# A change to a kernel

A Trainium2 kernel in raw Bass. Each change is traced through the code before it is run; then its result is given, and at the end why.

## The inputs

From the reference program:

~~~python
D_MODEL = 2048
BATCH = 1
SEQ = 512
DEPTH = 1
D_MIX = D_MODEL
SSM_WIDTH = D_MIX // 2
SSM_GROUP = 16
SSM_GROUPS = SSM_WIDTH // SSM_GROUP
SSM_STATE = 64
SSM_CHUNK = 128
DIFF_WIDTH = D_MIX // 4
DIFF_HEADS = 4
DIFF_HEAD_DIM = DIFF_WIDTH // (2 * DIFF_HEADS)
DIFF_V_DIM = 2 * DIFF_HEAD_DIM
XATTN_WIDTH = D_MIX - SSM_WIDTH - DIFF_WIDTH
XATTN_HEADS = 4
XATTN_HEAD_DIM = XATTN_WIDTH // XATTN_HEADS
MEM_TOKENS = 256
ROPE_THETA = 10000.0
Q_BLOCK = 128
NORM_EPS = 1e-6
MASK_VALUE = -1e30
_first_inputs = first_inputs
_narrow_inputs = first_inputs
DEPTH_2 = 2
CTX_LEN = 256
GRID_W = 64
D_MIX_2 = D_MODEL
HEAD_DIM = 128
ATTN_W = D_MIX_2 // 2
N_HEADS = ATTN_W // HEAD_DIM
N_KV_HEADS = 2
GQA_GROUP = N_HEADS // N_KV_HEADS
KV_W = N_KV_HEADS * HEAD_DIM
POOL_W = D_MIX_2 // 4
POOL_WINDOWS = (2, 4, 8, 16)
POOL_GROUPS = len(POOL_WINDOWS)
POOL_GC = POOL_W // POOL_GROUPS
FOURIER_W = D_MIX_2 - ATTN_W - POOL_W
FOURIER_GROUPS = 4
OFF_Q = 0
OFF_K = OFF_Q + ATTN_W
def setup_inputs(seed=0):
    out = dict(first_inputs(seed))
    for name, value in second_inputs(seed + 1).items():
        if name != "x":
            out[name + "_2"] = value
    return out
def setup_inputs(seed=0):
    import zlib
    import numpy as np
    out = dict(_drawn_inputs(seed))
    spreads = {}
    factors = {'b_glu': 4.925,
     'c_2': 8.0,
     'ctx_2': 8.0,
     'c_ctx_2': 8.0,
     'ada_w_2': 8.0,
     'ada_b_2': 53.067,
     'norm_g_2': 8.0,
     'w_in_2': 8.0,
     'q_norm_g_2': 64.0,
     'k_norm_g_2': 64.0,
     'pool_w_2': 8.0,
     'pool_scale_2': 8.0,
     'fourier_w_2': 8.0,
     'w_out_2': 8.0,
     'final_norm_g_2': 7.946}
    for name, (base, spread) in spreads.items():
        noise = np.random.default_rng([zlib.crc32(name.encode()), seed]).standard_normal(out[name].shape)
        drawn = base * np.exp(spread * noise) if base else spread * noise
        out[name] = __import__('jax').numpy.asarray(drawn.astype(out[name].dtype))
    for name, factor in factors.items():
        out[name] = (out[name] * factor).astype(out[name].dtype)
    return out
~~~

## The kernel

This version passes the check below. Parts that the changes do not touch are left out, as marked.

~~~python
import math
from contextlib import ExitStack
import numpy as np
import concourse.bass as bass
from concourse import mybir
F32 = mybir.dt.float32
F32R = mybir.dt.float32r
I32 = mybir.dt.int32
ALU = mybir.AluOpType
ACT = mybir.ActivationFunctionType
AX = mybir.AxisListType
P = 128
D = 2048
KC = D // P
T = 512
CT = 256
W = T + CT
# ... lines 18 to 20 left out
SSM_TILES = 32
SSM_CH = 8
S_FINE, S_COARSE = 32, 16
# ... lines 24 to 26 left out
LAYERS = 2
HEADS2, KV2 = 8, 2
COLS = {}
NCOL = 0
# ... lines 31 to 34 left out
    COLS[_name] = NCOL
# ... lines 36 to 39 left out
        self.h, self.base = handle, CREDIT
    def at(self, n):
        return self.base + n
class Steps:
    def __init__(self, eng, count):
        self.eng, self.count = eng, count
        self.n = count.base
        self.steps = 0
        self.sem, self.now = count.h, self.n
    def step(self):
        self.n = self.n + 1
        self.steps += 1
        self.sem, self.now = self.count.h, self.n
        return self.sem
    def tell(self, count, n):
        self.sem, self.now = count.h, count.at(n)
        return self.sem
    def loop(self, times, body, lag=False, missing=0):
# ... lines 58 to 60 left out
        per = head * 4 // 3 if lag else head + missing
# ... lines 62 to 69 left out
        self.sem, self.now = self.count.h, self.n
    def end(self):
        self.count.base = self.n
def first(i):
    return isinstance(i, int) and i == 0
def row(ap, n):
    if isinstance(n, int):
        return ap[n]
    return ap[bass.ds(n, 1)].rearrange("a p n -> (a p) n")
def program(nc, cp, const, rope2, cn_sn, cs, invcnt, pos, x_in, mem_in, ctx_in, w_in, w_mem, w_glu,
            w_out, w_in2, w_out2, ada_w, ssm_b, ssm_c, pool_w, four_w, out):
    ctx = ExitStack()
    with ctx:
        def sb(name, shape, dt=F32):
            return ctx.enter_context(nc.sbuf_tensor(name, shape, dt))
        counts = []
        def count(name):
            counts.append(Count(ctx.enter_context(nc.semaphore(name))))
            return counts[-1]
        def dram(name, shape):
            return nc.dram_tensor(name, shape, F32, kind="Internal").ap()
        h_hi = sb("h_hi", [P, KC, W], F32R)
        h_lo = sb("h_lo", [P, KC, W], F32R)
        w_hi = sb("w_hi", [P, 2, D], F32R)
        w_lo = sb("w_lo", [P, 2, D], F32R)
        raw = sb("raw", [P, 4, D])
        xw = sb("xw", [P, KC * W])
        ident = sb("ident_sb", [P, P])
        rot = sb("rot_sb", [P, P])
        ones = sb("ones_sb", [P, P])
        cv = sb("cv", [P, NCOL])
        mods = sb("mods", [P, LAYERS, 48, 2])
        wide = sb("wide", [P, 3 * W])
# ... lines 103 to 109 stand in the diff
        acc_sq, rstd, tmp = (wide[:, i * W:(i + 1) * W] for i in range(3))
        psum = [ctx.enter_context(nc.psum_tensor(f"ps{i}", [P, 1024], F32)) for i in range(4)]
        def bank(i):
            return psum[i // 2][:, (i % 2) * 512:(i % 2 + 1) * 512]
        proj = dram("proj", [IN1, P, T])
        mkv = dram("mkv", [8, P, CT])
        ys = dram("ys", [SSM_CH, P, T])
        proj2 = dram("proj2", [IN2, P, W])
        resid = dram("resid", [KC, P, W])
# ... lines 119 to 125 stand in the diff
        loaded = [count(f"loaded{i}") for i in range(8)]
        stored = [count(f"stored{i}") for i in range(4)]
        raw_full = [count(f"raw_full{i}") for i in range(4)]
        hi_done, lo_done = count("hi_done"), count("lo_done")
        w_used = count("w_used")
        acc_free = count("acc_free")
        acc_free_v = count("acc_free_v")
        staged = count("staged")
        va, vp, vv = count("steps_act"), count("steps_pool"), count("steps_vec")
        sq_ready, sq_summed = count("sq_ready"), count("sq_summed")
        sum_ready, rms_ready = count("sum_ready"), count("rms_ready")
        scaled, hi_ready = count("scaled"), count("hi_ready")
# ... lines 138 to 143 stand in the diff
                               "o_ready", "o_read"))
        q_in, q_out = ([count(f"{n}{i}") for i in range(4)] for n in ("q_in", "q_out"))
        (rope_in, mix_in, sq_done, sums_done, root_done, qn_done, rot_done, rot_read, q_done, up_in, uf_in, cnt_in,
         pgate_in, fgate_in, pool_st, four_st, chan_done, y_copied, four_done, pooled, pool_done, p_tanh, f_tanh,
         pool_out, four_out, resid_in, resid_out, mixd_in, mixd_hi, mixd_lo) = (count(n) for n in (
# ... lines 149 to 156 left out
        m1, m2, m3, m4, m5, m6 = (count(f"stage{i}") for i in range(1, 7))
        def linear(iters, wslot, nk, h0, segs, per_slot=1, store=None, act_out=None, vec_out=None,
# ... lines 159 to 169 left out
            def loop(st, body, lag=False):
                if side:
                    for i in range(iters):
                        body(i)
                else:
                    st.loop(iters, body, lag=lag)
# ... lines 176 to 178 left out
            with nc.Block() as block:
                @block.sync
                def _(sp):
                    def body(i):
# ... lines 183 to 275 left out
                    def _(pool):
                        if prologue:
                            operand_low(pool, prologue)
                        if side:
                            side.gpsimd(pool)
# ... lines 281 to 323 left out
        def prime(sp, wslot):
            for n in range(4):
                sp.dma_start(raw[:, n, :], wslot(n)).then_inc(raw_full[n].h, 16)
# ... lines 327 to 344 left out
                def _(sp):
                    sp.wait_ge(four_st.h, four_st.at(32))
                    prime(sp, wslot)
                @block.scalar
                def _(act):
                    square_sums(act, None, arrived)
                    act.wait_ge(sq_summed.h, sq_summed.at(KC))
                    act.activation(tmp, psum[1][:, 0:W], ACT.Sqrt, bias=lam[:, 7:8], scale=1.0 / D).then_inc(rms_ready.h, 1)
                @block.tensor
                def _(pe):
                    square_sums(None, pe, None)
                @block.vector
                def _(dve):
                    dve.wait_ge(rms_ready.h, rms_ready.at(1))
                    dve.reciprocal(rstd, tmp)
# ... lines 360 to 368 left out
                def _(sp):
                    prime(sp, wslot)
                @block.tensor
                def _(pe):
                    for a, b in ((0, T), (T, W)):
                        ins = pe.matmul(psum[0][:, a:b], ones[:], acc_sq[:, a:b], start=True, stop=True)
                    ins.then_inc(sum_ready.h, 1)
                @block.scalar
                def _(act):
                    act.wait_ge(sum_ready.h, sum_ready.at(1))
                    act.activation(tmp, psum[0][:, 0:W], ACT.Sqrt, bias=lam[:, 7:8], scale=1.0 / D).then_inc(rms_ready.h, 1)
                @block.vector
                def _(dve):
                    dve.wait_ge(rms_ready.h, rms_ready.at(1))
                    dve.reciprocal(rstd, tmp)
# ... lines 384 to 421 left out
        def setup():
# ... lines 423 to 427 left out
                def _(sp):
                    for c in counts:
                        sp.sem_inc(c.h, CREDIT)
            with nc.Block() as block:
# ... lines 432 to 444 left out
                def _(dve):
# ... lines 446 to 449 left out
                    dve.wait_ge(m1.h, m1.at(48))
                    l = COLS["lam"]
                    dve.tensor_tensor(lam[:, 0:2], cv[:, l:l + 2], cv[:, l + 2:l + 4], ALU.mult).then_inc(st.step(), 1)
                    dve.wait_ge(st.sem, st.now)
                    dve.tensor_scalar(lam[:, 2:4], lam[:, 0:2], 1.0, None, ALU.mult).then_inc(m3.h, 1)
                    dve.wait_ge(m4.h, m4.at(1))
                    c0 = COLS["cond"]
# ... lines 457 to 463 stand in the diff
                    dve.tensor_scalar(lam[:, 6:7], lam[:, 6:7], LAMBDA_INIT, None, ALU.add).then_inc(st.step(), 1)
                    for name, n, f in (("b_glu", 8, 0.5), ("pool_scale", 8, 0.5), ("subln", 1, 0.5 * (1.0 - LAMBDA_INIT))):
                        a = COLS[name]
                        dve.tensor_scalar(cv[:, a:a + n], cv[:, a:a + n], f, None, ALU.mult).then_inc(st.step(), 1)
# ... lines 468 to 470 left out
                def _(act):
                    act.wait_ge(m1.h, m1.at(48))
                    c0 = COLS["cond"]
                    act.activation(ccol[:].rearrange("p k s -> p (k s)"), cv[:, c0:c0 + 32], ACT.Tanh, scale=0.5).then_inc(m4.h, 1)
# ... lines 475 to 500 left out
        class SsmPrepare:
# ... lines 502 to 507 left out
            def __init__(self):
                n = self.n
                at = [self.start]
                def take(size):
                    at[0] += size
                    return xw[:, at[0] - size:at[0]]
                self.v = {name: take(n) for name in self.names}
# ... lines 515 to 521 stand in the diff
                    sp.wait_ge(low_ready.h, low_ready.at(KC - KC // 4))
                    sp.wait_ge(low_ready_v.h, low_ready_v.at(KC // 4))
                    sp.dma_start(self.c_raw.rearrange("p t c h -> p (t c h)"), ssm_c).then_inc(m1.h, 16)
                if n == 7:
                    sp.wait_ge(m6.h, m6.at(1))
                    sp.dma_start(ssm_cz.rearrange("c p n -> p c n"),
                                 self.cz.rearrange("p t c n -> p (t c n)").rearrange("p (c n) -> p c n", c=SSM_CH)).then_inc(m5.h, 16)
                    sp.wait_ge(m4.h, m4.at(1))
                    sp.dma_start(ssm_e.rearrange("c p n -> p c n"),
                                 self.e_sb.rearrange("p t c n -> p (t c n)").rearrange("p (c n) -> p c n", c=SSM_CH)).then_inc(m5.h, 16)
                    sp.wait_ge(m5.h, m5.at(32))
            def scalar(self, act, n):
# ... lines 534 to 538 left out
                if n == 2:
                    act.wait_ge(m3.h, m3.at(1))
                    act.activation(ssm_r[:], v["lrdt"], ACT.Exp).then_inc(m2.h, 1)
# ... lines 542 to 545 left out
            def gpsimd(self, pool):
                st = Steps(pool, vp)
                n = self.n
                pool.wait_ge(m1.h, m1.at(16))
                pool.wait_ge(z_ready.h, z_ready.at(1))
                zrb, zib, nzb = (self.v[x].rearrange("p (t o) -> p t o", o=1).to_broadcast([P, n, 32]) for x in ("zr", "zi", "nzi"))
                x1, x2 = (b_.rearrange("p (t h) -> p t h", h=32) for b_ in self.cb)
                c_re, c_im = self.c_raw[:, :, 0, :], self.c_raw[:, :, 1, :]
                for q, (a, b) in enumerate(((zrb, zib), (nzb, zrb))):
                    pool.wait_ge(st.sem, st.now)
                    pool.tensor_tensor(x1, c_re, a, ALU.mult).then_inc(st.step(), 1)
# ... lines 557 to 562 stand in the diff
                two_pi = 2.0 * math.pi
                c1, c2 = 6.28125, 0.0019350051879882812
                c3 = two_pi - c1 - c2
                magic = 12582912.0
                a_re, a_im = (cv[:, COLS[x]:COLS[x] + n] for x in ("a_re", "a_im"))
                wr, wi, wr2, wi2, t1, t2 = (v[x] for x in ("wr", "wi", "wr2", "wi2", "t1", "t2"))
                def ts(out_, a, x1, x2, o1, o2=None):
                    dve.wait_ge(st.sem, st.now)
                    if o2 is None:
                        dve.tensor_scalar(out_, a, x1, None, o1).then_inc(st.step(), 1)
                    else:
                        dve.tensor_scalar(out_, a, x1, x2, o1, o2).then_inc(st.step(), 1)
                def tt(out_, a, b, op):
                    dve.wait_ge(st.sem, st.now)
                    dve.tensor_tensor(out_, a, b, op).then_inc(st.step(), 1)
# ... lines 578 to 622 left out
                def powers(lo, sizes):
                    size = S_FINE if lo == 0 else S_COARSE
                    er, ei = self.e_sb[:, :, 0, lo:lo + size], self.e_sb[:, :, 1, lo:lo + size]
                    for m in sizes:
# ... lines 627 to 632 left out
                        x1, x2 = (b[:, 0:n * m].rearrange("p (t m) -> p t m", m=m) for b in self.big)
# ... lines 634 to 658 left out
                if slot == 7:
                    powers(S_FINE, (4, 8))
                    dve.wait_ge(st.sem, st.now)
                    dve.tensor_scalar(stat[:, 20:21], lam[:, 7:8], 1.0, None, ALU.mult).then_inc(m4.h, 1)
                    dve.wait_ge(m4.h, m4.at(1))
# ... lines 664 to 905 stand in the diff
        class GluPrepare:
# ... lines 907 to 913 left out
            def sync(self, sp, c):
                if c < 8:
                    sp.dma_start(y_at[c], ys[c]).then_inc(loaded[c].h, 16)
                    sp.dma_start(g_at[c], proj[8 + c]).then_inc(loaded[c].h, 16)
                    sp.wait_ge(m4.h, m4.at(c - 1))
                    sp.dma_start(self.u[c % 2], proj[c]).then_inc(loaded[c].h, 16)
# ... lines 920 to 956 left out
            def end(self):
                for c in range(8):
                    loaded[c].base += 48
                for m in (m1, m2, m3, m4, m5, m6, tanh_g, silu_done):
                    m.base += 8
        def glu():
            sg = [xw[:, GLU_G + (8 + q) * T:GLU_G + (9 + q) * T] for q in range(2)]
            cos1, sin1, k_, ang = (wide[:, q * T:(q + 1) * T] for q in range(4))
            part = xw[:, GLU_G + 10 * T:GLU_G + 11 * T]
# ... lines 966 to 971 left out
                def _(sp):
                    sp.dma_start(k_.bitcast(I32), pos.to_broadcast([P, T])).then_inc(m4.h, 16)
# ... lines 974 to 1060 left out
        def attention(heads, group, units, nkeys, qcols, q_src, k_src, v_src, g_src, chunk0, then, mixed=False):
            nch = nkeys // P
            at = [0]
            def take(size):
                at[0] += size
                return xw[:, at[0] - size:at[0]]
# ... lines 1067 to 1260 left out
            def take(size):
                at[0] += size
                return xw[:, at[0] - size:at[0]]
# ... lines 1264 to 1543 left out
                def _(pe):
                    pe.matmul(bank(0), ones[:], acc_sq[:, 0:T], start=True, stop=True).then_inc(m3.h, 1)
                    square_sums(None, pe, None)
# ... lines 1547 to 1600 left out
            def take(size):
                at[0] += size
                return xw[:, at[0] - size:at[0]]
# ... lines 1604 to 1870 left out
                def _(pool):
                    operand_low(pool, prologue)
# ... lines 1873 to 1952 left out
        def final_norm():
            with nc.Block() as block:
                @block.tensor
                def _(pe):
                    pe.matmul(bank(0), ones[:], acc_sq[:, 0:T], start=True, stop=True).then_inc(m3.h, 1)
                @block.scalar
                def _(act):
                    act.wait_ge(m3.h, m3.at(1))
                    act.activation(tmp[:, 0:T], bank(0), ACT.Sqrt, bias=lam[:, 7:8], scale=1.0 / D).then_inc(m4.h, 1)
                @block.vector
                def _(dve):
# ... lines 1964 to 1967 left out
                    for k in range(KC):
                        x = xk[:, k, 0:T]
                        dve.scalar_tensor_tensor(x, x, col("final", k), rstd[:, 0:T], ALU.mult, ALU.mult).then_inc(m1.h, 1)
                    st.end()
                @block.sync
                def _(sp):
                    for q in range(4):
                        sp.wait_ge(m1.h, m1.at(4 * q + 4))
                        sp.dma_start(out[:, 4 * q:4 * q + 4, :], xk[:, 4 * q:4 * q + 4, 0:T]).then_inc(m2.h, 16)
                    sp.wait_ge(m2.h, m2.at(64))
        setup()
        first_stats(lambda n: row(w_in, n))
        ssm = SsmPrepare()
# ... lines 1981 to 1989 stand in the diff
        prep.end()
# ... lines 1991 to 2025 left out
def _constants():
    f = np.float32
    ident = np.eye(P, dtype=f)
# ... lines 2029 to 2125 left out
~~~

## The check

Each version is built for the chip and then run in the instruction-level simulator with its race detector on. The run must end, and the outputs must be finite and agree with the reference within bounds. A version can fail by a data race, a semaphore race, a deadlock, NaN or inf, wrong values, a read of memory that it has not written, or a refusal by the build. The simulator fills memory that was never written with NaN and refuses most reads of bytes that still belong to an earlier tile.

## Change 1, to the kernel above

~~~diff
--- before.py
+++ after.py
@@ -103,7 +103,7 @@
         ssm_r = sb("ssm_r", [P, SSM_TILES])
         lam = sb("lam_sb", [P, 8])
         ccol = sb("ccol", [P, KC, 2])
-        cst = sb("cst", [P, 4, 32])
+        cst = sb("cst", [P, KC, 32])
         stat = sb("stat", [P, 32])
         raw1 = raw[:].rearrange("p a n -> p (a n)")
         xk = xw[:].rearrange("p (k n) -> p k n", k=KC)
@@ -119,7 +119,7 @@
         mixd = dram("mixd", [8, P, W])
         four_m = dram("four_m", [LAYERS, P, 8 * P])
         ssm_e = dram("ssm_e", [SSM_CH, P, 4 * 2 * (S_FINE + S_COARSE)])
-        ssm_cz = dram("ssm_cz", [SSM_CH, P, 4 * 2 * 32])
+        ssm_cz = dram("ssm_cz", [SSM_CH, P, 4 * 3 * 32])
         def col(name, i=0):
             return cv[:, bass.ds(COLS[name] + i, 1)] if not isinstance(i, int) else \
                 cv[:, COLS[name] + i:COLS[name] + i + 1]
@@ -138,6 +138,7 @@
         e_ready, e_free = count("e_ready"), count("e_free")
         b_ready, b_read, x_ready, y_ready, y_out = (count(n) for n in
                                                     ("b_ready", "b_read", "x_ready", "y_ready", "y_out"))
+        pair_used, ada_copied, ada_turned, mods_done = (count(n) for n in ("pair_used", "ada_copied", "ada_turned", "mods_done"))
         c_ready, ada_used, ada_added = (count(n) for n in ("c_ready", "ada_used", "ada_added"))
         s_ready, neg_max, exp_done, p_ready, t_ready, t_out, o_ready, o_read = (
             count(n) for n in ("s_ready", "neg_max", "exp_done", "p_ready", "t_ready", "t_out",
@@ -457,7 +458,7 @@
                     cflat = ccol[:].rearrange("p k s -> p (k s)")
                     dve.scalar_tensor_tensor(cflat, cflat, 1.0, cv[:, c0:c0 + 32], ALU.add, ALU.mult).then_inc(st.step(), 1)
                     dve.wait_ge(st.sem, st.now)
-                    dve.tensor_scalar(cflat, cflat, 0.5, None, ALU.mult).then_inc(st.step(), 1)
+                    dve.tensor_scalar(cst[:, :, 0:2], ccol[:], 0.5, None, ALU.mult).then_inc(st.step(), 1)
                     dve.wait_ge(m5.h, m5.at(1))
                     dve.tensor_tensor(lam[:, 6:7], lam[:, 4:5], lam[:, 5:6], ALU.subtract).then_inc(st.step(), 1)
                     dve.wait_ge(st.sem, st.now)
@@ -515,7 +516,7 @@
                 self.e_sb = take(n * 2 * (S_FINE + S_COARSE)).rearrange("p (t c n) -> p t c n", t=n, c=2)
                 self.big = [take(n * 16) for _ in range(2)]
                 self.c_raw = take(n * 64).rearrange("p (t c h) -> p t c h", t=n, c=2)
-                self.cz = take(n * 64).rearrange("p (t c h) -> p t c h", t=n, c=2)
+                self.cz = take(n * 96).rearrange("p (t c h) -> p t c h", t=n, c=3)
                 self.cb = [wide[:, q * 1024:(q + 1) * 1024] for q in range(2)]
             def sync(self, sp, n):
                 if n == 0:
@@ -557,6 +558,8 @@
                     pool.tensor_tensor(x2, c_im, b, ALU.mult).then_inc(st.step(), 1)
                     pool.wait_ge(st.sem, st.now)
                     pool.tensor_tensor(self.cz[:, :, q, :], x1, x2, ALU.subtract).then_inc(st.tell(m6, 1) if q else st.step(), 1)
+                    if q == 0:
+                        pool.tensor_tensor(self.cz[:, :, 2, :], x2, x1, ALU.subtract).then_inc(st.step(), 1)
                 st.end()
             def vector(self, st, slot):
                 v, n, dve = self.v, self.n, st.eng
@@ -664,242 +667,241 @@
             def end(self):
                 for m, value in ((m1, 16), (m2, 4), (m3, 3), (m4, 1), (m5, 32), (m6, 1), (z_ready, 1)):
                     m.base += value
-        def ssm_half(l):
+        def ssm_and_conditions(then):
+            slots, chunks = SSM_TILES, SSM_CH
             at = [0]
             def take(size):
                 at[0] += size
                 return xw[:, at[0] - size:at[0]]
             ee = [[take(T) for _ in range(2)] for _ in range(2)]
-            gt = [take(T) for _ in range(4)]
-            t = [take(T) for _ in range(6)]
-            xr, xi, u = take(T), take(T), take(T)
+            gt = [take(T) for _ in range(3)]
+            t = [take(T) for _ in range(4)]
+            part = [[take(T) for _ in range(4)] for _ in range(2)]
+            u = take(T)
             b_sb = take(4 * 2 * P).rearrange("p (j c s) -> p j c s", j=4, c=2)
-            cz = take(4 * 2 * 32).rearrange("p (j c h) -> p j c h", j=4, c=2)
+            cz = take(4 * 3 * 32).rearrange("p (j c h) -> p j c h", j=4, c=3)
             e_sb = take(4 * 2 * (S_FINE + S_COARSE)).rearrange("p (j c n) -> p j c n", j=4, c=2)
-            yst = take(T)
-            stg = [take(T) for _ in range(2)]
-            ada_acc = wide[:, 0:3 * T]
-            acc = [bank(0), bank(1)]
-            b_ps = [bank(2), bank(3)]
-            y_ps = bank(4)
-            ada_ps = [bank(5), bank(6), bank(7)]
-            block0 = 8 + 16 * l
+            ada_sb, yst = wide[:, 0:T], wide[:, T:2 * T]
+            stg = [wide[:, 2 * T:3 * T], wide[:, 3 * T:4 * T]]
+            acc, y_ps = bank(0), bank(1)
+            b_ps = [[bank(2), bank(3)], [bank(4), bank(5)]]
+            ada_ps = [bank(6), bank(7)]
+            block0 = 8
+            per = 3
+            full_at = [(KC * (z + 1) - 1) // per for z in range(3 * LAYERS)]
             with nc.Block() as block:
                 @block.sync
                 def _(sp):
-                    def body(i):
-                        sp.wait_ge(b_ready.h, b_ready.at(4 * i))
-                        sp.dma_start(b_sb.rearrange("p j c s -> p (j c s)"), row(ssm_b, i + 4 * l)).then_inc(loaded[0].h, 16)
-                        sp.dma_start(u, row(proj, i + 4 * l)).then_inc(loaded[0].h, 16)
-                        sp.wait_ge(e_ready.h, e_ready.at(4 * i))
-                        sp.dma_start(e_sb.rearrange("p j c n -> p (j c n)"), row(ssm_e, i + 4 * l)).then_inc(loaded[1].h, 16)
-                        for j in range(4):
-                            n = 4 * i + j
-                            if j == 1:
-                                sp.wait_ge(y_ready.h, y_ready.at(4 * i))
-                                sp.dma_start(cz.rearrange("p j c h -> p (j c h)"), row(ssm_cz, i + 4 * l)).then_inc(loaded[2].h, 16)
-                            sp.wait_ge(hi_done.h, hi_done.at(n))
-                            sp.wait_ge(lo_done.h, lo_done.at(n))
-                            sp.dma_start(raw[:, 0, :], row(w_in, n + block0)).then_inc(raw_full[0].h, 16)
-                            for r in range(3):
-                                sp.wait_ge(ada_used.h, ada_used.at(3 * n - 2 + r))
-                                sp.dma_start(raw[:, 1 + r, :], ada_w[l, r](n)).then_inc(raw_full[1 + r].h, 16)
-                            if not (first(i) and j < 2):
-                                sp.wait_ge(staged.h, staged.at(n - 1))
-                                sp.dma_start(row(proj, n - 2 + block0), stg[j % 2]).then_inc(stored[j % 2].h, 16)
-                            if j == 0 and not first(i):
-                                sp.wait_ge(y_out.h, y_out.at(i))
-                                sp.dma_start(row(ys, i - 1 + 4 * l), yst).then_inc(stored[2].h, 16)
-                    Steps(sp, vp).loop(4, body)
-                    for n in (14, 15):
+                    for n in range(slots):
+                        i, j = divmod(n, 4)
+                        if j == 0:
+                            sp.wait_ge(b_ready.h, b_ready.at(2 * i))
+                            sp.dma_start(b_sb.rearrange("p j c s -> p (j c s)"), ssm_b[i]).then_inc(loaded[0].h, 16)
+                            sp.dma_start(u, proj[i]).then_inc(loaded[0].h, 16)
+                            sp.wait_ge(e_ready.h, e_ready.at(4 * i))
+                            sp.dma_start(e_sb.rearrange("p j c n -> p (j c n)"), ssm_e[i]).then_inc(loaded[1].h, 16)
+                        sp.wait_ge(hi_done.h, hi_done.at(n))
+                        sp.wait_ge(lo_done.h, lo_done.at(n))
+                        sp.dma_start(raw[:, 0, :], w_in[n + block0]).then_inc(raw_full[0].h, 16)
+                        for r in range(per):
+                            m = per * n + r
+                            l, z, k = m // (3 * KC), m // KC % 3, m % KC
+                            sp.wait_ge(ada_used.h, ada_used.at(m - 2))
+                            sp.dma_start(raw[:, 1 + r, :], ada_w[l, z](k)).then_inc(raw_full[1 + r].h, 16)
+                        if j == 1:
+                            sp.wait_ge(pair_used.h, pair_used.at(2 * i))
+                            sp.dma_start(cz.rearrange("p j c h -> p (j c h)"), ssm_cz[i]).then_inc(loaded[2].h, 16)
+                        if n >= 2:
+                            sp.wait_ge(staged.h, staged.at(n - 1))
+                            sp.dma_start(proj[n - 2 + block0], stg[n % 2]).then_inc(stored[n % 2].h, 16)
+                        if j == 1 and i:
+                            sp.wait_ge(y_out.h, y_out.at(i))
+                            sp.dma_start(ys[i - 1], yst).then_inc(stored[2].h, 16)
+                    for r in range(4):
+                        if r == 0:
+                            sp.wait_ge(hi_done.h, hi_done.at(slots))
+                            sp.wait_ge(lo_done.h, lo_done.at(slots))
+                        else:
+                            sp.wait_ge(ada_used.h, ada_used.at(per * (slots - 1) + r))
+                        sp.dma_start(raw[:, r, :], then(r)).then_inc(raw_full[r].h, 16)
+                    for n in (slots - 2, slots - 1):
                         sp.wait_ge(staged.h, staged.at(n + 1))
-                        sp.dma_start(row(proj, n + block0), stg[n % 2]).then_inc(stored[n % 2].h, 16)
-                    sp.wait_ge(y_out.h, y_out.at(4))
-                    sp.dma_start(row(ys, 3 + 4 * l), yst).then_inc(stored[2].h, 16)
-                    sp.wait_ge(stored[0].h, stored[0].at(16 * 8))
-                    sp.wait_ge(stored[1].h, stored[1].at(16 * 8))
-                    sp.wait_ge(stored[2].h, stored[2].at(16 * 4))
+                        sp.dma_start(proj[n + block0], stg[n % 2]).then_inc(stored[n % 2].h, 16)
+                    sp.wait_ge(y_out.h, y_out.at(chunks))
+                    sp.dma_start(ys[chunks - 1], yst).then_inc(stored[2].h, 16)
+                    for q in range(2):
+                        sp.wait_ge(stored[q].h, stored[q].at(16 * slots // 2))
+                    sp.wait_ge(stored[2].h, stored[2].at(16 * chunks))
                 @block.gpsimd
                 def _(pool):
                     st = Steps(pool, vp)
-                    def body(i):
-                        pool.wait_ge(loaded[1].h, loaded[1].at(16 * (i + 1)))
-                        for j in range(4):
-                            n = 4 * i + j
-                            pool.wait_ge(e_free.h, e_free.at(n - 1))
-                            f_re, f_im = (e_sb[:, j, c, 0:S_FINE].rearrange("p (o s) -> p o s", o=1)
-                                          .to_broadcast([P, S_COARSE, S_FINE]) for c in range(2))
-                            c_re, c_im = (e_sb[:, j, c, S_FINE:].rearrange("p (s o) -> p s o", o=1)
-                                          .to_broadcast([P, S_COARSE, S_FINE]) for c in range(2))
-                            g_ = [x.rearrange("p (a b) -> p a b", b=S_FINE) for x in gt]
-                            pool.wait_ge(st.sem, st.now)
-                            for q, (a, b) in enumerate(((f_re, c_re), (f_im, c_im), (f_re, c_im), (f_im, c_re))):
-                                pool.tensor_tensor(g_[q], a, b, ALU.mult).then_inc(st.step(), 1)
-                            pool.wait_ge(st.sem, st.now)
-                            pool.tensor_tensor(ee[j % 2][0], gt[0], gt[1], ALU.subtract).then_inc(st.step(), 1)
-                            pool.wait_ge(st.sem, st.now)
-                            pool.tensor_tensor(ee[j % 2][1], gt[2], gt[3], ALU.add).then_inc(st.tell(e_ready, n + 1), 1)
-                    st.loop(4, body)
+                    for n in range(slots):
+                        i, j = divmod(n, 4)
+                        if j == 0:
+                            pool.wait_ge(loaded[1].h, loaded[1].at(16 * (i + 1)))
+                        f_re, f_im = (e_sb[:, j, c, 0:S_FINE].rearrange("p (o s) -> p o s", o=1)
+                                      .to_broadcast([P, S_COARSE, S_FINE]) for c in range(2))
+                        c_re, c_im = (e_sb[:, j, c, S_FINE:].rearrange("p (s o) -> p s o", o=1)
+                                      .to_broadcast([P, S_COARSE, S_FINE]) for c in range(2))
+                        g_ = [x.rearrange("p (a b) -> p a b", b=S_FINE) for x in gt]
+                        pool.wait_ge(st.sem, st.now)
+                        pool.tensor_tensor(g_[0], f_re, c_re, ALU.mult).then_inc(st.step(), 1)
+                        pool.tensor_tensor(g_[1], f_im, c_im, ALU.mult).then_inc(st.step(), 1)
+                        pool.wait_ge(st.sem, st.now)
+                        pool.tensor_tensor(g_[2], f_re, c_im, ALU.mult).then_inc(st.step(), 1)
+                        pool.wait_ge(x_ready.h, x_ready.at(n - 1))
+                        pool.tensor_tensor(ee[n % 2][0], gt[0], gt[1], ALU.subtract).then_inc(st.step(), 1)
+                        pool.wait_ge(st.sem, st.now)
+                        pool.tensor_tensor(g_[1], f_im, c_re, ALU.mult).then_inc(st.step(), 1)
+                        pool.wait_ge(st.sem, st.now)
+                        pool.tensor_tensor(ee[n % 2][1], gt[2], gt[1], ALU.add).then_inc(st.tell(e_ready, n + 1), 1)
                     st.end()
                 @block.scalar
                 def _(act):
-                    st = Steps(act, va)
-                    def body(i):
-                        act.wait_ge(ada_used.h, ada_used.at(12 * i))
-                        act.activation(cst[:, :, 0:2], ccol[:].rearrange("p k s -> p (k s)")[:, bass.ds(i * 8, 8)]
-                                       .rearrange("p (k s) -> p k s", s=2) if not isinstance(i, int) else
-                                       ccol[:, 4 * i:4 * i + 4, :], ACT.Copy).then_inc(c_ready.h, 1)
-                        for j in range(4):
-                            n = 4 * i + j
-                            act.wait_ge(raw_full[0].h, raw_full[0].at(16 * (n + 1)))
-                            act.wait_ge(w_used.h, w_used.at(n - 1))
-                            act.activation(w_hi[:, j % 2, :], raw[:, 0, :], ACT.Copy).then_inc(hi_done.h, 1)
-                            if not (first(i) and j == 0):
-                                out_(n - 1, (j - 1) % 2)
-                            if j == 0 and not first(i):
-                                y_copy(i - 1)
-                    def out_(n, par):
+                    def out_(n):
                         act.wait_ge(w_used.h, w_used.at(n + 1))
-                        if isinstance(n, int):
-                            act.wait_ge(stored[par].h, stored[par].at(16 * (n // 2)))
-                        else:
-                            act.wait_ge(stored[par].h, stored[par].at(8 * (n - par)))
-                        act.activation(stg[par], acc[par], ACT.Copy).then_inc(staged.h, 1)
+                        act.wait_ge(stored[n % 2].h, stored[n % 2].at(16 * (n // 2)))
+                        act.activation(stg[n % 2], acc, ACT.Copy).then_inc(staged.h, 1)
                     def y_copy(c):
-                        act.wait_ge(y_ready.h, y_ready.at(4 * c + 4))
+                        act.wait_ge(pair_used.h, pair_used.at(2 * c + 2))
                         act.wait_ge(stored[2].h, stored[2].at(16 * c))
                         act.activation(yst, y_ps, ACT.Copy).then_inc(y_out.h, 1)
-                    st.loop(4, body)
-                    out_(15, 1)
-                    y_copy(3)
-                    st.end()
+                    def ada_copy(z):
+                        act.wait_ge(ada_used.h, ada_used.at(KC * (z + 1)))
+                        act.wait_ge(ada_turned.h, ada_turned.at(z))
+                        act.activation(ada_sb, ada_ps[z % 2], ACT.Copy).then_inc(ada_copied.h, 1)
+                    for n in range(slots):
+                        i, j = divmod(n, 4)
+                        act.wait_ge(raw_full[0].h, raw_full[0].at(16 * (n + 1)))
+                        act.wait_ge(w_used.h, w_used.at(n - 1))
+                        act.activation(w_hi[:, n % 2, :], raw[:, 0, :], ACT.Copy).then_inc(hi_done.h, 1)
+                        if n - 1 in full_at:
+                            ada_copy(full_at.index(n - 1))
+                        if j == 1 and i:
+                            y_copy(i - 1)
+                        if n:
+                            out_(n - 1)
+                    ada_copy(3 * LAYERS - 1)
+                    out_(slots - 1)
+                    y_copy(chunks - 1)
                 @block.vector
                 def _(dve):
                     st = Steps(dve, vv)
-                    dve.memset(ada_acc, 0.0).then_inc(st.step(), 1)
-                    def body(i):
-                        for j in range(4):
-                            n = 4 * i + j
-                            dve.wait_ge(hi_done.h, hi_done.at(n + 1))
-                            dve.tensor_tensor(w_lo[:, j % 2, :], raw[:, 0, :], w_hi[:, j % 2, :].bitcast(F32),
-                                              ALU.subtract).then_inc(lo_done.h, 1)
-                            er, ei = ee[j % 2]
-                            dve.wait_ge(b_ready.h, b_ready.at(n + 1))
-                            dve.wait_ge(e_ready.h, e_ready.at(n + 1))
-                            dve.tensor_tensor(t[0], b_ps[0], er, ALU.mult).then_inc(st.step(), 1)
-                            dve.tensor_tensor(t[1], b_ps[1], ei, ALU.mult).then_inc(st.step(), 1)
-                            dve.tensor_tensor(t[2], b_ps[1], er, ALU.mult).then_inc(st.step(), 1)
-                            dve.tensor_tensor(t[3], b_ps[0], ei, ALU.mult).then_inc(st.tell(b_read, n + 1), 1)
+                    def conditions(z):
+                        l, r = divmod(z, 3)
+                        b0 = COLS["ada_b"] + 48 * l + 16 * r
+                        g0 = COLS["norm_g"] + 16 * l
+                        dve.wait_ge(ada_turned.h, ada_turned.at(z + 1))
+                        for s in range(2):
+                            m_ = mods[:, l, 16 * r:16 * r + 16, s].rearrange("p (q m) -> p q m", q=4)
+                            ins = dve.tensor_tensor(m_, ada_ps[z % 2].rearrange("p (m q z) -> p q m z", m=4, q=4)[:, :, :, s],
+                                                    cv[:, b0:b0 + 16].rearrange("p (q m) -> p q m", q=4), ALU.add)
+                            if s:
+                                ins.then_inc(mods_done.h, 1)
+                            else:
+                                ins.then_inc(st.step(), 1)
+                        if r == 1:
                             dve.wait_ge(st.sem, st.now)
-                            dve.tensor_tensor(t[4], t[0], t[1], ALU.add).then_inc(st.step(), 1)
-                            dve.tensor_tensor(t[5], t[2], t[3], ALU.subtract).then_inc(st.step(), 1)
-                            dve.wait_ge(st.sem, st.now)
-                            if j == 3:
-                                dve.wait_ge(ada_used.h, ada_used.at(12 * (i + 1)))
-                                for r in range(3):
-                                    ins = dve.tensor_tensor(ada_acc[:, r * T:(r + 1) * T], ada_acc[:, r * T:(r + 1) * T],
-                                                            ada_ps[r], ALU.add)
-                                    if r < 2:
-                                        ins.then_inc(st.step(), 1)
-                                    else:
-                                        ins.then_inc(st.tell(ada_added, i + 1), 1)
-                            mag = ssm_r[:, bass.ds(n + 16 * l, 1)] if not isinstance(n, int) else ssm_r[:, n + 16 * l:n + 16 * l + 1]
-                            dve.tensor_tensor_scan(t[0], mag.to_broadcast([P, T]), t[4], 0.0, ALU.mult, ALU.add).then_inc(st.step(), 1)
-                            dve.tensor_tensor_scan(t[1], mag.to_broadcast([P, T]), t[5], 0.0, ALU.mult, ALU.add).then_inc(st.step(), 1)
-                            dve.wait_ge(st.sem, st.now)
-                            dve.tensor_tensor(t[2], t[0], er, ALU.mult).then_inc(st.step(), 1)
-                            dve.tensor_tensor(t[3], t[1], ei, ALU.mult).then_inc(st.step(), 1)
-                            dve.tensor_tensor(t[4], t[0], ei, ALU.mult).then_inc(st.step(), 1)
-                            dve.tensor_tensor(t[5], t[1], er, ALU.mult).then_inc(st.tell(e_free, n + 1), 1)
-                            dve.wait_ge(st.sem, st.now)
-                            dve.wait_ge(y_ready.h, y_ready.at(n))
-                            dve.tensor_tensor(xr, t[2], t[3], ALU.subtract).then_inc(st.step(), 1)
-                            dve.tensor_tensor(xi, t[4], t[5], ALU.add).then_inc(st.tell(x_ready, n + 1), 1)
-                            dve.wait_ge(st.sem, st.now)
-                    st.loop(4, body)
+                            dve.wait_ge(mods_done.h, mods_done.at(z + 1))
+                            for s in range(2):
+                                m_ = mods[:, l, 16:32, s]
+                                dve.scalar_tensor_tensor(m_, m_, 1.0, cv[:, g0:g0 + 16], ALU.add, ALU.mult).then_inc(st.step(), 1)
+                    for n in range(slots):
+                        i, j = divmod(n, 4)
+                        dve.wait_ge(hi_done.h, hi_done.at(n + 1))
+                        dve.tensor_tensor(w_lo[:, n % 2, :], raw[:, 0, :], w_hi[:, n % 2, :].bitcast(F32),
+                                          ALU.subtract).then_inc(lo_done.h, 1)
+                        er, ei = ee[n % 2]
+                        b_re, b_im = b_ps[n % 2]
+                        p_ = part[n % 2]
+                        dve.wait_ge(b_ready.h, b_ready.at(n // 2 + 1))
+                        dve.wait_ge(e_ready.h, e_ready.at(n + 1))
+                        dve.wait_ge(st.sem, st.now)
+                        dve.tensor_tensor(t[0], b_re, er, ALU.mult).then_inc(st.step(), 1)
+                        dve.tensor_tensor(t[1], b_im, ei, ALU.mult).then_inc(st.step(), 1)
+                        dve.tensor_tensor(t[2], b_im, er, ALU.mult).then_inc(st.step(), 1)
+                        dve.tensor_tensor(t[3], b_re, ei, ALU.mult).then_inc(st.tell(b_read, n + 1), 1)
+                        dve.wait_ge(st.sem, st.now)
+                        dve.tensor_tensor(t[0], t[0], t[1], ALU.add).then_inc(st.step(), 1)
+                        dve.tensor_tensor(t[2], t[2], t[3], ALU.subtract).then_inc(st.step(), 1)
+                        dve.wait_ge(st.sem, st.now)
+                        mag = ssm_r[:, n:n + 1]
+                        dve.tensor_tensor_scan(t[1], mag.to_broadcast([P, T]), t[0], 0.0, ALU.mult, ALU.add).then_inc(st.step(), 1)
+                        dve.tensor_tensor_scan(t[3], mag.to_broadcast([P, T]), t[2], 0.0, ALU.mult, ALU.add).then_inc(st.step(), 1)
+                        dve.wait_ge(st.sem, st.now)
+                        dve.wait_ge(pair_used.h, pair_used.at(n // 2))
+                        dve.tensor_tensor(p_[0], t[1], er, ALU.mult).then_inc(st.step(), 1)
+                        dve.tensor_tensor(p_[1], t[3], ei, ALU.mult).then_inc(st.step(), 1)
+                        dve.tensor_tensor(p_[2], t[1], ei, ALU.mult).then_inc(st.step(), 1)
+                        dve.tensor_tensor(p_[3], t[3], er, ALU.mult).then_inc(x_ready.h, 1)
+                        dve.wait_ge(st.sem, st.now)
+                        dve.wait_ge(x_ready.h, x_ready.at(n + 1))
+                        if n - 1 in full_at:
+                            conditions(full_at.index(n - 1))
+                    conditions(3 * LAYERS - 1)
+                    dve.wait_ge(st.sem, st.now)
                     st.end()
                 @block.tensor
                 def _(pe):
-                    def state_out(c, j, m):
-                        pe.wait_ge(x_ready.h, x_ready.at(m + 1))
+                    def state_out(m):
+                        c, j = divmod(m, 4)
+                        pe.wait_ge(x_ready.h, x_ready.at(m + 2))
                         pe.wait_ge(loaded[2].h, loaded[2].at(16 * (c + 1)))
                         if j == 0:
                             pe.wait_ge(y_out.h, y_out.at(c))
-                        yq = y_ps[32 * j:32 * j + 32, :]
-                        pe.matmul(yq, cz[:, j, 0, :], xr, start=True, stop=False)
-                        pe.matmul(yq, cz[:, j, 1, :], xi, start=False, stop=True).then_inc(y_ready.h, 1)
-                    def body(i):
-                        for j in range(4):
-                            n = 4 * i + j
-                            if j == 0:
-                                pe.wait_ge(c_ready.h, c_ready.at(i + 1))
-                                pe.wait_ge(ada_added.h, ada_added.at(i))
-                            for r in range(3):
-                                pe.wait_ge(raw_full[1 + r].h, raw_full[1 + r].at(16 * (n + 1)))
-                                for q in range(4):
-                                    ins = pe.matmul(ada_ps[r][32 * q:32 * q + 32, :], cst[:, j, :],
-                                                    raw[:, 1 + r, q * T:(q + 1) * T], start=j == 0, stop=j == 3)
-                                ins.then_inc(ada_used.h, 1)
+                        for q, z in enumerate((0, 2, 1, 1)):
+                            for h in range(2):
+                                ins = pe.matmul(y_ps[32 * (j + h):32 * (j + h) + 32, :], cz[:, j + h, z, :], part[h][q],
+                                                start=q == 0, stop=q == 3)
+                        ins.then_inc(pair_used.h, 1)
+                    def turn(z):
+                        pe.wait_ge(ada_copied.h, ada_copied.at(z + 1))
+                        for m in range(4):
+                            ins = pe.transpose(ada_ps[z % 2][:, m * P:(m + 1) * P], ada_sb[:, m * P:(m + 1) * P], ident[:])
+                        ins.then_inc(ada_turned.h, 1)
+                    for n in range(slots):
+                        i, j = divmod(n, 4)
+                        if n % 2 == 0:
                             pe.wait_ge(loaded[0].h, loaded[0].at(32 * (i + 1)))
                             pe.wait_ge(b_read.h, b_read.at(n))
-                            pe.matmul(b_ps[0], b_sb[:, j, 0, :], u, start=True, stop=True)
-                            pe.matmul(b_ps[1], b_sb[:, j, 1, :], u, start=True, stop=True).then_inc(b_ready.h, 1)
-                            if j > 0:
-                                state_out(i, j - 1, n - 1)
-                            elif not first(i):
-                                state_out(i - 1, 3, n - 1)
-                            pe.wait_ge(lo_done.h, lo_done.at(n + 1))
-                            pe.wait_ge(staged.h, staged.at(n - 1))
-                            for k in range(KC):
-                                wh = w_hi[:, j % 2, k * P:(k + 1) * P]
-                                wl = w_lo[:, j % 2, k * P:(k + 1) * P]
-                                pe.matmul(acc[j % 2], wh, h_hi[:, k, 0:T], start=k == 0, stop=False)
-                                pe.matmul(acc[j % 2], wh, h_lo[:, k, 0:T], start=False, stop=False)
-                                ins = pe.matmul(acc[j % 2], wl, h_hi[:, k, 0:T], start=False, stop=k == KC - 1)
-                            ins.then_inc(w_used.h, 1)
-                    Steps(pe, vp).loop(4, body)
-                    state_out(3, 3, 15)
-            for s, v in ((loaded[0], 128), (loaded[1], 64), (loaded[2], 64), (b_ready, 16), (b_read, 16), (e_ready, 16),
-                         (e_free, 16), (x_ready, 16), (y_ready, 16), (y_out, 4), (c_ready, 4), (ada_used, 48),
-                         (ada_added, 4), (hi_done, 16), (lo_done, 16), (w_used, 16), (staged, 16), (stored[0], 128),
-                         (stored[1], 128), (stored[2], 64)):
+                            for c in range(2):
+                                for h in range(2):
+                                    g = 32 * (j + h)
+                                    ins = pe.matmul(b_ps[h][c], b_sb[g:g + 32, j + h, c, :], u[g:g + 32, :], start=True, stop=True)
+                            ins.then_inc(b_ready.h, 1)
+                        for r in range(per):
+                            m = per * n + r
+                            z, k = m // KC, m % KC
+                            pe.wait_ge(raw_full[1 + r].h, raw_full[1 + r].at(16 * (n + 1)))
+                            if k == 0:
+                                pe.wait_ge(mods_done.h, mods_done.at(z - 1))
+                            for q in range(4):
+                                ins = pe.matmul(ada_ps[z % 2][32 * q:32 * q + 32, :], cst[:, k, :],
+                                                raw[:, 1 + r, q * T:(q + 1) * T], start=k == 0, stop=k == KC - 1)
+                            ins.then_inc(ada_used.h, 1)
+                        if n - 1 in full_at:
+                            turn(full_at.index(n - 1))
+                        pe.wait_ge(lo_done.h, lo_done.at(n + 1))
+                        pe.wait_ge(staged.h, staged.at(n))
+                        for k in range(KC):
+                            if k == 4 and n >= 2 and n % 2 == 0:
+                                state_out(n - 2)
+                            wh = w_hi[:, n % 2, k * P:(k + 1) * P]
+                            wl = w_lo[:, n % 2, k * P:(k + 1) * P]
+                            pe.matmul(acc, wh, h_hi[:, k, 0:T], start=k == 0, stop=False)
+                            pe.matmul(acc, wh, h_lo[:, k, 0:T], start=False, stop=False)
+                            ins = pe.matmul(acc, wl, h_hi[:, k, 0:T], start=False, stop=k == KC - 1)
+                        ins.then_inc(w_used.h, 1)
+                    state_out(slots - 2)
+                    turn(3 * LAYERS - 1)
+            for s, v in ((loaded[0], 32 * chunks), (loaded[1], 16 * chunks), (loaded[2], 16 * chunks), (b_ready, slots // 2),
+                         (b_read, slots), (e_ready, slots), (x_ready, slots), (y_out, chunks), (pair_used, slots // 2), (ada_used, per * slots), (ada_copied, 3 * LAYERS),
+                         (ada_turned, 3 * LAYERS), (mods_done, 3 * LAYERS), (hi_done, slots), (lo_done, slots),
+                         (w_used, slots), (staged, slots), (stored[0], 16 * slots // 2), (stored[1], 16 * slots // 2),
+                         (stored[2], 16 * chunks)):
                 s.base += v
             for r in raw_full:
-                r.base += 256
-        def ada_finish(l, then=None):
-            with nc.Block() as block:
-                if then:
-                    @block.sync
-                    def _(sp):
-                        prime(sp, then)
-                @block.tensor
-                def _(pe):
-                    for r in range(3):
-                        for m in range(4):
-                            ins = pe.transpose(bank(r)[:, m * P:(m + 1) * P], wide[:, r * T + m * P:r * T + (m + 1) * P], ident[:])
-                        ins.then_inc(m1.h, 1)
-                @block.vector
-                def _(dve):
-                    b0 = COLS["ada_b"] + 48 * l
-                    for r in range(3):
-                        dve.wait_ge(m1.h, m1.at(r + 1))
-                        for s in range(2):
-                            dve.tensor_tensor(
-                                mods[:, l, 16 * r:16 * r + 16, s].rearrange("p (q m) -> p q m", q=4),
-                                bank(r).rearrange("p (m q z) -> p q m z", m=4, q=4)[:, :, :, s],
-                                cv[:, b0 + 16 * r:b0 + 16 * r + 16].rearrange("p (q m) -> p q m", q=4), ALU.add)
-            m1.base += 3
-            with nc.Block() as block:
-                @block.vector
-                def _(dve):
-                    st = Steps(dve, vv)
-                    sc = mods[:, l, 16:32, :]
-                    dve.tensor_scalar(sc, sc, 1.0, None, ALU.add).then_inc(st.step(), 1)
-                    dve.wait_ge(st.sem, st.now)
-                    g0 = COLS["norm_g"] + 16 * l
-                    for s in range(2):
-                        dve.tensor_tensor(mods[:, l, 16:32, s], mods[:, l, 16:32, s], cv[:, g0:g0 + 16], ALU.mult).then_inc(st.step(), 1)
-                    st.end()
+                r.base += 16 * slots
         GLU_Y, GLU_G = 4 * CT, 4 * CT + 8 * T
         y_at = [xw[:, GLU_Y + c * T:GLU_Y + (c + 1) * T] for c in range(8)]
         g_at = [xw[:, GLU_G + c * T:GLU_G + (c + 1) * T] for c in range(8)]
@@ -1981,9 +1983,7 @@
         linear(2, lambda n: row(w_in, n), KC, 0, [(0, T)], store=lambda n: row(proj, n), primed=True, side=ssm,
                prologue=[(0, T, lambda k: col("norm_pre", k), None), (T, W, lambda k: col("norm_mem", k), None)])
         ssm.end()
-        for l in range(LAYERS):
-            ssm_half(l)
-            ada_finish(l, (lambda n: row(w_mem, n)) if l else None)
+        ssm_and_conditions(lambda n: row(w_mem, n))
         prep = GluPrepare()
         linear(2, lambda n: row(w_mem, n), KC, 0, [(T, W)], store=lambda n: row(mkv, n), primed=True, side=prep,
                then=lambda n: w_glu[n])
~~~

### Trace

1. The hunks in order.
- `cst` grows from [P,4,32] to [P,KC,32].
- DRAM `ssm_cz` goes from 4\*2\*32 to 4\*3\*32 per row.
- Counts `pair_used`, `ada_copied`, `ada_turned`, `mods_done` are added.
- Setup: half of `ccol` now goes to `cst[:, :, 0:2]`.
- `SsmPrepare.cz` has three planes, n\*96, and gpsimd writes plane 2.
- `ssm_half` and `ada_finish` become `ssm_and_conditions`: 32 unrolled slots, new xw/wide layout, banks 0..7 reassigned, new waits and bases.
- The call site makes one call.

2. SBUF bytes per partition. h_hi and h_lo take 98304, w_hi and w_lo 32768, raw 32768, xw 49152: 212992. ident, rot and ones add 1536, mods 768, wide 9216: 224512. ssm_r 128, lam 32, ccol 128, stat 128 and cst 2048 bring 226976. Against 229376 (224 KiB), 2400 remain for `cv`, or 600 columns. Column names visible in the printed lines sum to about 300, but NCOL is in left-out lines. The Trainium skill's 208 KiB usable figure is already exceeded before the change, so this build does not hold that reserve. The total is not closed, only likely to fit.

3. New layout in xw (12288 floats). ee 2048, gt 1536 (3584), t 2048 (5632), part 4096 (9728), u 512 (10240), b_sb 1024 (11264), cz 384 (11648), e_sb 384 (12032). It fits. wide holds 2304 and four T slices need 2048. `tmp` is overwritten, but the printed norm blocks consume it with `dve.reciprocal(rstd, tmp)`.

4. In SsmPrepare the last takes are 3072+1024+2048+3072 = 9216, leaving 3072 for `start` and the n=32 vectors. Both are in left-out lines. The store rearranges t c n = 3072 into 8 rows of 384, which matches `ssm_cz` and the new [4,3,32] tile.

5. Pool plane 2. At q=0, cz0 = x1-x2 and cz2 = x2-x1 each step once. The q=1 trip first waits `st.now`, which counts both, before rewriting x1. `m6` comes on the q=1 result, after that wait, so all planes are finished before the store.

6. `cst`. Is columns 2:32 zero, and is that fill ordered before `cst[:, :, 0:2]`? The fill is in left-out lines. The new write follows `dve.wait_ge(st.sem, st.now)`, which orders earlier stepped Vector work. A fill on another engine could not be checked here. PE reads it only in a later block.

7. Algebra. Old y = cz0(p0-p1)+cz1(p2+p3). New planes `(0, 2, 1, 1)` give cz0·p0 - cz0·p1 + cz1·p2 + cz1·p3. With t[1], t[3] as scan outputs, p0=t1·er, p1=t3·ei, p2=t1·ei, p3=t3·er. Equal.

8. Pool loop. gt[0], gt[1] are made, waited, and subtracted into ee0. gt[1] is rewritten only after another `st` wait covering that subtraction and gt[2]. ee[n%2] was last read by Vector slot n-2, whose `x_ready` is n-1; the wait is `x_ready.at(n - 1)`. e_sb reload waits `e_ready.at(4 * i)`; every product reading e_sb is waited before the op that raises it.

9. B matmuls use rows 32(j+h). A tile holds 128 states = 2 groups = 32 channels, and its output goes to `y_ps[32*(j+h)...]`, so only those 32 rows of B carry weights. Start partitions 0/32/64/96 are legal by the Trainium skill's tensor-engine page. The PSUM page warns about two row tiles writing one bank together: h=0 uses banks 2,3 and h=1 uses 4,5, and the next pair waits `b_read.at(n)`. No shared bank. A single increment on the last matmul is sound, since that page states matmuls complete in program order.

10. Vector loop, slots 0, 1, 6. Slot 0 waits b_ready 1, e_ready 1. Slot 1 waits b_ready 1 again and uses banks 4,5. t[] reuse: the slot ends waiting both `st` and `x_ready.at(n + 1)`. part[n%2] is rewritten after `pair_used.at(n // 2)`: slot 6 needs 3, raised by state_out(4), issued in PE slot 6. PE slot 6 needs only lo_done 7, issued at the start of Vector slot 6. No cycle. x_ready covers p0..p2, since the VectorE page says the next op starts only after the pipe empties, and the queue is FIFO.

11. acc is one bank now. PE slot n waits `staged.at(n)`, raised by out_(n-1), which waits w_used n. Act slot n does w_hi (w_used n-1) first, so PE gets lo_done n+1. state_out at k==4 interrupts the acc group, but its bank is 1, and `start` clears only its own bank and quadrant by the PSUM page. y_copy(i-1) waits pair_used 2i (PE slot 4i), and state_out(4i) waits y_out.at(i). PE reaches that in slot 4i+2, Act performed the copy in 4i+1.

12. Adaptation. full_at = 5,10,15,21,26,31. At slot 6 Act copies z=0 after ada_used 16, PE turns after ada_copied 1, Vector reads after ada_turned 1. z=2 starts at m=32, slot 10, into bank 6 and waits mods_done 1, given in Vector slot 6. z=3 starts in slot 16 and waits mods_done 2, given in slot 11. During ada_copy PE writes only the other bank of 6/7. The last z=5 is copied, turned and read after the loops: ada_copy(5) precedes out_(31) and y_copy(7), while PE runs state_out(30) then turn(5). These terminate. ada_sb reuse waits `ada_turned.at(z)`.

13. Conditions: index m\*128+32q+s maps to chunk 4q+m, as before. At r=1 the step and `mods_done.at(z + 1)` are both waited before (m+1)·norm_g in place. k runs 0..15 with start and stop once, so dropping the accumulator is exact in form.

14. Loads. raw[1+r] for m waits ada_used m-2, meaning m-3 was consumed. m//48, m//16%3, m%16 reach (1,2,15) at m=95. b_sb/u waits b_ready 2i, cz waits pair_used 2i with the load in slot 4i+1 and first use in 4i+2. Prime for r=1 waits 94, exactly m=93 consumed. Stores: out_(n) waits stored 16(n//2), matching earlier stores on that parity.

15. Bases. raw_full 512 with the four primed loads left for `linear`; loaded 256/128/128; stored 256/256/128; b_ready 16, b_read 32, x_ready 32, pair_used 16, ada_used 96; the adaptation counts 6. c_ready, ada_added, e_free and y_ready are neither raised nor based. m1's removed 3 goes with its removed increments.

16. Forecast: no printed line fails. The riskiest new access is Vector rewriting `part` against a state_out moved inside the weight loop, closed by `dve.wait_ge(pair_used.h, pair_used.at(n // 2))`. Residual doubt lies in left-out sizes (NCOL, SsmPrepare start) and the `cst` fill.

Verdict before the run: it passes the check (chance of passing: 81 in 100).

### Result

The version passed the check. It also gave the right result on a Trainium2 chip.

## Why change 1 passed

A near version deadlocked:

~~~text
DeadlockException: Deadlock detected!
simulate(): machine quiescent with 25 timeline(s) still parked — deadlock:
  core 0 I-5589: parked on SemWait { wait: SyncWait { sync_type: semaphore, id: 121, ant_name: Some("staged"), wait_mode: sem_ge_imm, wait_value: Some(45), wait_reg: None }, receive_overhead_ns: 0 }
  core 0 I-5661: parked on SemWait { wait: SyncWait { sync_type: semaphore, id: 112, ant_name: Some("raw_full0"), wait_mode: sem_ge_imm, wait_value: Some(580), wait_reg: None }, receive_overhead_ns: 4 }
[cut]
~~~

From that version to this one:

~~~diff
--- before.py
+++ after.py
@@ -901,7 +901,6 @@
                          (stored[2], 16 * chunks)):
                 s.base += v
-            raw_full[0].base += 16 * (slots + 1)
-            for r in range(1, 4):
-                raw_full[r].base += 16 * (slots + 1)
+            for r in raw_full:
+                r.base += 16 * slots
         GLU_Y, GLU_G = 4 * CT, 4 * CT + 8 * T
         y_at = [xw[:, GLU_Y + c * T:GLU_Y + (c + 1) * T] for c in range(8)]
~~~

The easiest place to break is the hand-off of `raw_full` to the next `linear`, which runs with `primed=True`. Within `ssm_and_conditions`, each of the four `raw_full` counts gets 32 loads of 16, or 512. The loop over `then(r)` then adds a 33rd load of 16 for the next block. That increment belongs to the consumer, so the base must stop before it: `r.base += 16 * slots` gives 512, and the next block's first wait at 16 above the base is met by the primed load.

The near version added `16 * (slots + 1)`, or 528, so every later target was 16 too high. The primed load cannot meet such a wait, and the load that could lies behind consumption of the primed one. Its message shows a timeline parked on `raw_full0` at 580; with the passing base the same target would be 564. That this is the consumer's first wait is likely, since the message names no source line and the body of `linear` is left out. The park on `staged` at 45 is likely downstream.

Within the block, the chain `pair_used`, `x_ready`, `staged` has no cycle. The deciding rule comes from the code: a base counts increments already spent, not those raised early for the next block. The result reports a correct run on the chip too.

The trace in hindsight. The forecast was right. Step 15 decided it: "raw_full 512 with the four primed loads left for `linear`" is exactly what the near version got wrong, though step 16 ranked the rewrite of `part` as riskier.

Step 10 is false in "the next op starts only after the pipe empties": the VectorE page says a next op that is not held starts earlier, and that the DRAIN is not a data-visibility fence. PE waits on `x_ready` for the newest p0 to p2; the skill page's strict FIFO queue is a better support than the DRAIN, and the run raised no race. Step 10 is also too narrow in "PE slot 6 needs only lo_done 7": before `state_out(4)` finishes, that slot also waits, among others, `b_read.at(6)`, `ada_copied.at(1)`, `staged.at(6)`, `x_ready.at(6)` and `y_out.at(1)`. Of all its waits only `lo_done` depends on Vector slot 6, so the conclusion of no cycle stands.

The pass settles the doubts about NCOL and SBUF space (step 2), `start` (step 4) and the `cst` fill (step 6), all of which rested on left-out lines.

To carry over. When a block issues prefetch loads for the next block, count the increments its base adds against the loads it consumed itself, and leave the primed ones out if the consumer waits for them from its own base.
